# A change to a kernel

A Trainium2 kernel in raw Bass. Each change is traced through the code before it is run; then its result is given, and at the end why.

## The inputs

From the reference program:

~~~python
D_MODEL = 1024
BATCH = 1
SEQ = 512
DEPTH = 2
HEAD_DIM = 64
EPS = 1e-6
NEG_INF = -1e30
A_HEADS = 8
A_BRANCHES = ((128, 1), (512, 4), (2048, 16))
T5_BUCKETS = 32
T5_MAX_DIST = 1024
B_HEADS = 8
B_Q_RANK = 768
B_KV_RANK = 256
B_NOPE = 64
B_ROPE = 32
B_V = 64
ROPE_BASE = 10000.0
ATTN_BLOCK = 128
C_GROUPS = 8
C_GROUP_W = 64
C_CHUNK = 128
C_WIDTH = C_GROUPS * C_GROUP_W
D_HEADS = 8
GRID_W = 64
NA_ROWS = 8
NA_COLS = 16
FFN_HIDDEN = -(-8 * D_MODEL // (3 * 256)) * 256
A_WIDTH = A_HEADS * HEAD_DIM
D_WIDTH = D_HEADS * HEAD_DIM
EVEN_IN = 3 * A_WIDTH + B_Q_RANK + B_KV_RANK + B_ROPE
EVEN_MIX = A_WIDTH + B_HEADS * B_V
ODD_IN = 2 * C_WIDTH + 3 * D_WIDTH
ODD_MIX = C_WIDTH + D_WIDTH
N_EVEN = (DEPTH + 1) // 2
N_ODD = DEPTH // 2
CTX_LEN = 256
DN_HEADS = 4
DN_DK = 128
DN_DV = 128
DN_CHUNK = 64
DN_CONV_W = 3
QK_W = DN_HEADS * DN_DK
V_W = DN_HEADS * DN_DV
QKV_W = 2 * QK_W + V_W
POOL_WINDOWS = (2, 4, 8, 16)
POOL_GROUP = D_MODEL // 8
SC_CONV_W = 3
def setup_inputs(seed=0):
    out = dict(first_inputs(seed))
    for name, value in second_inputs(seed + 1).items():
        if name != "x":
            out[name + "_2"] = value
    return out
def setup_inputs(seed=0):
    import zlib
    import numpy as np
    out = dict(_drawn_inputs(seed))
    spreads = {}
    factors = {'ev_q_gain': 8.0,
     'ev_kv_gain': 6.069,
     'od_rpb': 2.822,
     'ctx_2': 17.897,
     'c_ctx_2': 54.745,
     'norm_mix_2': 3.924,
     'norm_ffn_2': 6.821,
     'norm_final_2': 7.325,
     'dn_a_log_2': 3.828,
     'dn_norm_2': 8.0}
    for name, (base, spread) in spreads.items():
        noise = np.random.default_rng([zlib.crc32(name.encode()), seed]).standard_normal(out[name].shape)
        drawn = base * np.exp(spread * noise) if base else spread * noise
        out[name] = __import__('jax').numpy.asarray(drawn.astype(out[name].dtype))
    for name, factor in factors.items():
        out[name] = (out[name] * factor).astype(out[name].dtype)
    return out
~~~

## The kernel

This version passes the check below. Parts that the changes do not touch are left out, as marked.

~~~python
import math
from contextlib import ExitStack
import numpy as np
import concourse.bass as bass
from concourse import mybir
from concourse.alu_op_type import AluOpType as ALU
F32 = mybir.dt.float32
ACT = mybir.ActivationFunctionType
AX = mybir.AxisListType
P = 128
SEQ, D, CTX = 512, 1024, 256
KT = D // P
TT = SEQ // P
HD = 64
# ... lines 15 to 18 left out
HEADS = 8
PAIRS = HEADS // 2
Q_RANK, KV_RANK, ROPE = 768, 256, 32
QT, KVT = Q_RANK // P, KV_RANK // P
MLA_SCALE = (HD + ROPE) ** -0.5
GRID, NA_COLS = 64, 16
TABLE_W = 896
ROWS7 = 15
DN_HEADS, DK, CHUNK = 4, 128, 64
EXPERTS, CAP, DE = 16, 64, 512
ET = DE // P
ADA_T = 6 * KT
# ... lines 31 to 33 left out
        self.sem, self.before = handle, 0
class Steps:
    def __init__(self, signal, names, rounds=1, unit=1):
        self.sem, self.start, self.unit = signal.sem, signal.before, unit
        self.index = {n: i + 1 for i, n in enumerate(names)}
        self.per_round = len(names)
        signal.before += rounds * len(names) * unit
    def at(self, name, r=0):
        return (r * self.per_round + self.index[name]) * self.unit + self.start
class Core:
    def __init__(self, nc, ctx):
        self.nc, self.ctx, self.buffers = nc, ctx, 0
        self.bank = ctx.enter_context(nc.psum_tensor("bank", [P, 8, 512], F32))
        self.pe, self.act, self.dve, self.pool, self.pe1, self.act1, self.dve1 = (
            Signal(ctx.enter_context(nc.semaphore(f"{n}_steps")))
            for n in ("pe", "act", "dve", "pool", "pe1", "act1", "dve1"))
        self.load = [Signal(ctx.enter_context(nc.semaphore(f"load{i}"))) for i in range(8)]
        self.store = Signal(ctx.enter_context(nc.semaphore("store")))
        self.spread = Signal(ctx.enter_context(nc.semaphore("tables_spread")))
    def sb(self, stack, name, shape, dtype=F32):
        self.buffers += 1
        return stack.enter_context(self.nc.sbuf_tensor(f"{name}_{self.buffers}", shape, dtype))
# ... lines 56 to 82 left out
def norm_stage(k, src, tiles, tok, gain, dst, scale=None, shift=None):
# ... lines 84 to 87 left out
    with ExitStack() as stack:
# ... lines 89 to 93 left out
        with k.nc.Block(no_gpsimd_drain=True) as block:
            @block.scalar
            def _(a):
# ... lines 97 to 101 left out
                if shift is not None:
                    for t in range(tiles):
                        a.wait_ge(dve.sem, dve.at(f"out{t}"))
                        a.activation(dst[:, t, :], dst[:, t, :], ACT.Identity,
                                     bias=shift[:, t:t + 1]).then_inc(act.sem, 1)
# ... lines 107 to 134 left out
def feature_stage(k, weights, kt, ntiles, src, take, parts=1, tok=SEQ):
    rounds = ntiles // 2
    width = parts * kt * P
    landed = [Steps(k.load[s], ["tile"], rounds, 16) for s in range(2)]
# ... lines 139 to 141 left out
    with ExitStack() as stack:
        ring = k.sb(stack, "weight_ring", [P, 2, width])
# ... lines 144 to 209 left out
def token_stage(k, weights, kt, src, take, halves=1):
    landed = Steps(k.load[0], ["panel"], unit=16)
    names = [f"tile{t}{h}" for t in range(TT) for h in range(halves)]
    pe, act = Steps(k.pe, names), Steps(k.act, names)
    with ExitStack() as stack:
        panel = k.sb(stack, "panel", [P, kt, halves * 512])
# ... lines 216 to 221 left out
                pe_.wait_ge(landed.sem, landed.at("panel"))
# ... lines 223 to 234 left out
        for rows, view in views(h):
# ... lines 236 to 242 left out
    pe, dve = Steps(k.pe, ["bias"]), Steps(k.dve, ["half0", "half1"])
# ... lines 244 to 270 left out
                v.wait_ge(pe.sem, pe.at("bias"))
# ... lines 272 to 275 left out
def rpb_table_stage(k, rpb, scratch):
    arrived = Steps(k.load[0], ["in"], unit=16)
    dve = Steps(k.dve, ["zero", "table"])
    rows, cols = HEADS * ROWS7, 2 * NA_COLS - 1
    with ExitStack() as stack:
        raw = k.sb(stack, "rpb_raw", [rows, cols])
        wide = k.sb(stack, "rpb_wide", [rows, P])
        with k.nc.Block(no_gpsimd_drain=True) as block:
            @block.sync
            def _(sp):
# ... lines 286 to 291 left out
                spread_tables(k, sp, lambda h: [(slice(g * GRID, (g + 1) * GRID), bass.AP(
                    scratch.tensor, h * ROWS7 * P + g * P, steps)) for g in range(2)])
            @block.vector
            def _(v):
                v.memset(wide[:, :], 0.0).then_inc(dve.sem, 1)
                v.wait_ge(dve.sem, dve.at("zero"))
                v.wait_ge(arrived.sem, arrived.at("in"))
                v.tensor_scalar(wide[:, 48:48 + cols], raw[:, :], 8.0, None, ALU.mult).then_inc(dve.sem, 1)
# ... lines 300 to 307 stand in the diff
    pool = Steps(k.pool, ["masked0", "masked1"], PAIRS)
    with ExitStack() as stack:
        q_plain = k.sb(stack, "q_plain", [P, SEQ])
        q_pair = k.sb(stack, "q_pair", [P, SEQ])
        k_pair = k.sb(stack, "k_pair", [P, SEQ])
# ... lines 313 to 319 stand in the diff
        with k.nc.Block(no_gpsimd_drain=True) as block:
            @block.sync
            def _(sp):
                sp.wait_ge(k.spread.sem, k.spread.before)
                with sp.Fori(0, PAIRS) as r:
                    for s in range(2):
                        sp.wait_ge(dve.sem, dve.at(f"biased{s}{TT - 1}", r - 1))
                        sp.dma_start(table[:, s, :], k.tables[bass.ds(2 * r + s, 1), :, :]
                                     .rearrange("o p w -> p (o w)")).then_inc(tables[s].sem, 16)
            @block.gpsimd
            def _(g):
                if mask is None:
                    g.sem_inc(pool.sem, 2 * PAIRS)
                    return
                with g.Fori(0, PAIRS) as r:
                    for s in range(2):
                        g.wait_ge(tables[s].sem, tables[s].at("table", r))
                        both = table[:, s, :].rearrange("p (m c) -> p m c", c=GRID)
                        g.tensor_tensor(both, both, mask.unsqueeze(1).to_broadcast([P, TABLE_W // GRID, GRID]),
                                        ALU.add).then_inc(pool.sem, 1)
            @block.tensor
# ... lines 341 to 367 stand in the diff
                    for s, t in heads:
                        a.wait_ge(dve.sem, dve.at(f"biased{s}{t}", r))
                        a.activation(prob[:, s, t, :], prob[:, s, t, :], ACT.Exp, bias=neg_max[:, s, t:t + 1],
                                     scale=-1.0, accum_out=den[:, s, t:t + 1]).then_inc(act.sem, 1)
                    for s, t in heads:
                        a.wait_ge(dve.sem, dve.at(f"rden{s}", r))
                        a.activation(prob[:, s, t, :], prob[:, s, t, :], ACT.Copy,
                                     scale=rden[:, s, t:t + 1]).then_inc(act.sem, 1)
# ... lines 376 to 382 stand in the diff
                    v.tensor_copy(q_pair[:, :], q_plain[:, ::-1])
                    v.tensor_copy(v_pair[:, :, :], v_tok[:, :, bass.ds(P * r, P)]).then_inc(dve.sem, 1)
                    for s, t in heads:
                        if t == 0 and mask is None:
                            v.wait_ge(tables[s].sem, tables[s].at("table", r))
                        if t == 0 and mask is not None:
# ... lines 389 to 395 stand in the diff
                    for s in range(2):
# ... lines 397 to 408 stand in the diff
    pe = Steps(k.pe, [f"key{n}" for n in range(4)] + [f"value{t}" for t in range(TT)])
    act = Steps(k.act, [f"value{t}" for t in range(TT)])
    dve = Steps(k.dve, ["cos", "sin", "rope0", "rope1"] + [f"key{n}" for n in range(4)])
    with ExitStack() as stack:
# ... lines 413 to 415 left out
        with k.nc.Block(no_gpsimd_drain=True) as block:
# ... lines 417 to 440 left out
            def _(v):
# ... lines 442 to 444 left out
                for s in range(2):
                    v.tensor_tensor(k_heads[64:96, s, :], rot[64:96, 0, :], rot[64:96, 1, :],
                                    ALU.add).then_inc(dve.sem, 1)
# ... lines 448 to 450 left out
def latent_attention_stage(k, w_uq, c_q, key_T, k_heads, v_tok, out, first):
# ... lines 452 to 458 stand in the diff
                + [f"weight{s}{t}" for s, t in heads], PAIRS)
    with ExitStack() as stack:
        ring = k.sb(stack, "uq_ring", [P, 2, QT * P])
        q_heads = k.sb(stack, "q_heads", [96, 2, SEQ])
# ... lines 463 to 469 stand in the diff
        rden = k.sb(stack, "rden", [P, 2, TT])
        with k.nc.Block(no_gpsimd_drain=True) as block:
            @block.sync
            def _(sp):
                with sp.Fori(0, PAIRS) as r:
                    for s in range(2):
                        sp.wait_ge(pe.sem, pe.at(f"query{s}", r - 1))
                        sp.dma_start(ring[:, s, :], w_uq[bass.ds(2 * r + s, 1), :, :]
                                     .rearrange("o p w -> p (o w)")).then_inc(landed[s].sem, 16)
            @block.tensor
            def _(pe_):
                with pe_.Fori(0, PAIRS) as r:
                    for s in range(2):
                        pe_.wait_ge(landed[s].sem, landed[s].at("tile", r))
# ... lines 484 to 488 left out
                        for c in range(QT):
                            last = pe_.matmul(k.bank[:, 6, :], ring[:, s, c * P:(c + 1) * P], c_q[:, c, :],
# ... lines 491 to 499 left out
                    for s in range(2):
                        pe_.wait_ge(act.sem, act.at(f"weight{s}{TT - 1}", r))
                        for c in range(TT):
                            n = s * TT + c
                            if n >= 2:
                                pe_.wait_ge(dve.sem, dve.at(f"turned{(n - 2) // TT}{(n - 2) % TT}", r))
                            for t in range(TT):
# ... lines 507 to 517 stand in the diff
                    for s in range(2):
                        a.wait_ge(pe.sem, pe.at(f"query{s}", r))
                        a.activation(q_heads[0:HD, s, :], k.bank[0:HD, 6, :], ACT.Copy).then_inc(act.sem, 1)
                        a.wait_ge(dve.sem, dve.at(f"neg{s}", r))
                        for t in range(TT):
                            a.activation(prob[:, s, t, :], k.bank[:, t, :], ACT.Exp, bias=neg_max[:, s, t:t + 1],
                                         scale=MLA_SCALE, accum_out=den[:, s, t:t + 1]).then_inc(act.sem, 1)
                    for s, t in heads:
                        a.wait_ge(dve.sem, dve.at(f"rden{s}", r))
                        a.activation(prob[:, s, t, :], prob[:, s, t, :], ACT.Copy,
                                     scale=rden[:, s, t:t + 1]).then_inc(act.sem, 1)
# ... lines 529 to 535 stand in the diff
                    for s in range(2):
                        v.wait_ge(pe.sem, pe.at(f"query{s}", r))
# ... lines 538 to 542 left out
                        v.tensor_tensor(q_heads[64:96, s, :], rot[64:96, 0, :], rot[64:96, 1, :],
                                        ALU.add).then_inc(dve.sem, 1)
                        for t in range(TT):
                            v.wait_ge(pe.sem, pe.at(f"score{s}{t}", r))
# ... lines 547 to 551 left out
                    for s in range(2):
                        v.wait_ge(act.sem, act.at(f"exp{s}{TT - 1}", r))
                        v.reciprocal(rden[:, s, :], den[:, s, :]).then_inc(dve.sem, 1)
# ... lines 555 to 564 stand in the diff
    pe, dve = Steps(k.pe, ["tile"]), Steps(k.dve, ["tile"])
    cols = rows.stop - rows.start
    with ExitStack() as stack:
        tile = k.sb(stack, "small_tile", [P, kt, cols])
        with k.nc.Block(no_gpsimd_drain=True) as block:
            @block.sync
            def _(sp):
                sp.dma_start(tile[:, :, :], weights).then_inc(landed.sem, 16)
            @block.tensor
            def _(pe_):
                pe_.wait_ge(landed.sem, landed.at("tile"))
                for c in range(kt):
                    last = pe_.matmul(k.bank[rows, 0, :], tile[:, c, :], src[:, c, :], start=(c == 0), stop=(c == kt - 1))
                last.then_inc(pe.sem, 1)
            @block.vector
            def _(v):
                v.wait_ge(pe.sem, pe.at("tile"))
                v.tensor_copy(dst, k.bank[rows, 0, :]).then_inc(dve.sem, 1)
# ... lines 583 to 660 left out
        feature_stage(k, w_gu, KT, FT, h, SwiGlu(hidden), parts=2)
        feature_stage(k, w_down, FT, KT, hidden, AddTo(x))
def first_block(k, x, h, a):
    vec = k.vec
    with ExitStack() as stack:
# ... lines 666 to 686 left out
        ffn(k, x, h, vec["norm_ffn0"], a["gu0"], a["down0"])
        norm_stage(k, x, KT, SEQ, vec["norm_mix1"], h)
        rpb_table_stage(k, a["od_rpb"], k.rpb_scratch)
        with ExitStack() as inner:
# ... lines 691 to 695 left out
        with ExitStack() as inner:
# ... lines 697 to 701 left out
            table_attention_stage(k, raw, v_tok, k.col_mask, mix, 4)
        feature_stage(k, a["od_out"], KT, KT, mix, AddTo(x))
# ... lines 704 to 727 stand in the diff
                             ACT.Sigmoid).then_inc(act.sem, 1)
# ... lines 729 to 764 stand in the diff
    silu = finish == "silu"
    dve = Steps(k.dve, [f"tap{j}_{t}" for j in range(3) for t in range(n)] + ([] if silu else [f"gate{t}" for t in range(n)]))
    act = Steps(k.act, [f"silu{t}" for t in range(n)] if silu else [])
    with k.nc.Block(no_gpsimd_drain=True) as block:
        @block.vector
        def _(v):
            for j in range(3):
                for t in range(n):
# ... lines 773 to 775 left out
                    else:
                        v.wait_ge(dve.sem, dve.at(f"tap{j - 1}_{t}"))
                        v.scalar_tensor_tensor(out[:, t, :], raw[:, t, j:j + width], tap, out[:, t, :],
                                               ALU.mult, ALU.add).then_inc(dve.sem, 1)
# ... lines 780 to 803 left out
    for name, before, part in (("rest_high", "power", ln2_high), ("rest", "rest_high", math.log(2.0) - ln2_high)):
# ... lines 805 to 817 left out
def gates_stage(k, w_gates, h, dm, beta_rows, gam_rows, beta_col, gam_col):
    landed = Steps(k.load[0], ["in"], unit=16)
    pe = Steps(k.pe, ["gates", "turned"])
# ... lines 821 to 825 left out
    with ExitStack() as stack:
# ... lines 827 to 832 left out
        before = k.sb(stack, "sums_before", [8, 2, BLOCKS])
        with k.nc.Block(no_gpsimd_drain=True) as block:
# ... lines 835 to 854 left out
            def _(a):
                a.wait_ge(pe.sem, pe.at("gates"))
# ... lines 857 to 859 left out
                for n, (at, tok) in enumerate(pieces):
                    last = a.activation(t["shifted"][:, at:at + tok], k.bank[0:8, 2 + n, 0:tok], ACT.Identity,
                                        bias=k.vec["dt_bias"][0:8, :])
# ... lines 863 to 865 left out
                a.wait_ge(dve.sem, dve.at("one"))
# ... lines 867 to 876 left out
                v.tensor_scalar(t["one"], t["exp"], 1.0, None, ALU.add).then_inc(dve.sem, 1)
# ... lines 878 to 880 left out
                v.tensor_scalar(t["same"], t["back"], 0.0, None, ALU.is_equal).then_inc(dve.sem, 1)
# ... lines 882 to 889 left out
                v.tensor_tensor(t["same"], t["same"], t["exp"], ALU.mult).then_inc(dve.sem, 1)
# ... lines 891 to 923 left out
                v.wait_ge(pe.sem, pe.at("turned"))
                v.tensor_copy(beta_col[:, :, :], k.bank[:, 4, 0:48].rearrange("p (j r) -> p j r", r=8))
                v.tensor_copy(gam_col[:, :, :], k.bank[:, 5, 0:48].rearrange("p (j r) -> p j r", r=8)).then_inc(dve.sem, 1)
def qk_norm_stage(k, dm, qkv):
# ... lines 928 to 931 left out
    pe = Steps(k.pe, ["sums"] + [f"broad{i}_{p}" for i, p in broad])
    dve = Steps(k.dve, ["inverse", "scaled"] + [f"unit{i}_{p}" for i, p in broad])
    with ExitStack() as stack:
# ... lines 935 to 937 left out
        with k.nc.Block(no_gpsimd_drain=True) as block:
# ... lines 939 to 942 left out
                a.wait_ge(pe.sem, pe.at("sums"))
# ... lines 944 to 947 left out
            def _(pe_):
                pe_.wait_ge(act.sem, act.at(f"square{n - 1}"))
                for p, (at, tok) in enumerate(pieces):
                    heads = range(n) if p == 0 else range(DN_HEADS, n)
# ... lines 952 to 977 left out
def delta_stage(k, dm, qkv, beta_rows, gam_rows, beta_col, gam_col, state, out, ntiles, col0, row0):
# ... lines 979 to 996 left out
    with ExitStack() as stack:
# ... lines 998 to 1007 left out
        A, B, C, D_ = ([k.bank[:, 4 * d + i, :] for d in range(2)] for i in range(4))
        with k.nc.Block(no_gpsimd_drain=True) as block:
            @block.tensor
            def _(pe_):
                with pe_.Fori(0, ntiles) as r:
# ... lines 1013 to 1024 left out
                        pe_.wait_ge(dve[d].sem, dve[d].at("last", r))
# ... lines 1026 to 1062 left out
                    for i in range(2):
# ... lines 1064 to 1074 left out
                        for d in range(2):
                            rows = slice(order[d][i] * CHUNK, (order[d][i] + 1) * CHUNK)
                            pe_.wait_ge(dve[d].sem, dve[d].at(f"w{i}", r))
                            for hh in range(H):
                                c = slice(hh * P, (hh + 1) * P)
                                if full:
                                    to = D_[d][:, hh * P + rows.start:hh * P + rows.stop]
# ... lines 1082 to 1091 left out
                        a.wait_ge(pe[d].sem, pe[d].at("gates", r))
# ... lines 1093 to 1102 left out
            def _(v):
                def done(d, name, r):
                    v.wait_ge(dve[d].sem, dve[d].at(name, r))
                with v.Fori(0, ntiles) as r:
# ... lines 1107 to 1119 left out
                        v.wait_ge(pe[d].sem, pe[d].at("gates", r))
# ... lines 1121 to 1163 left out
                    for i in range(2):
                        for d in range(2):
                            rows = slice(order[d][i] * CHUNK, (order[d][i] + 1) * CHUNK)
# ... lines 1167 to 1190 left out
def even_output_stage(k, dm, o, z, pool, w_pool, out):
    rows, lead = SEQ // GRID, 8
    wide = GRID + 2 * lead
    landed = Steps(k.load[0], ["in"], unit=16)
# ... lines 1195 to 1198 left out
    with ExitStack() as stack:
# ... lines 1200 to 1204 left out
        sums = k.sb(stack, "sums", [P, 2, rows, wide])
        diff = k.sb(stack, "pool_diff", [P, 4, SEQ])
        with k.nc.Block(no_gpsimd_drain=True) as block:
# ... lines 1208 to 1228 left out
            def _(v):
# ... lines 1230 to 1234 left out
                for g in range(4):
                    v.wait_ge(dve.sem, dve.at(f"pad{g}"))
                    src = padded[:, g, :, :]
                    for j in range(g + 1):
                        half = 2 ** j // 2
# ... lines 1240 to 1269 left out
def route_stage(k, router, h, aff, slot_rows, slot_col, h_tok):
    landed = Steps(k.load[0], ["in"], unit=16)
# ... lines 1272 to 1274 left out
    rounds = CAP // 8
    dve = Steps(k.dve, ["max", "shifted", "sum", "rden", "aff", "aff_T"]
                + [f"{n}{i}" for i in range(rounds) for n in ("best", "taken")] + ["chosen", "count", "numbered", "slot", "col"])
    with ExitStack() as stack:
# ... lines 1279 to 1289 left out
        with k.nc.Block(no_gpsimd_drain=True) as block:
# ... lines 1291 to 1325 left out
            def _(v):
# ... lines 1327 to 1348 left out
                v.tensor_tensor_scan(count[:, :], k.ones[0:EXPERTS, 0:1].to_broadcast([EXPERTS, SEQ]), chosen[:, :], 0.0,
                                     ALU.mult, ALU.add).then_inc(dve.sem, 1)
# ... lines 1351 to 1353 left out
                v.tensor_scalar(slot_rows[:, :], count[:, :], -1.0, None, ALU.add).then_inc(dve.sem, 1)
                v.wait_ge(pe.sem, pe.at("slot_T"))
# ... lines 1356 to 1364 stand in the diff
        ring = k.sb(stack, "expert_ring", [P, 6, 4096])
        sel = k.sb(stack, "select", [P, TT, 2, CAP])
        tok_T = k.sb(stack, "tokens_T", [P, KT, P])
        gate = k.sb(stack, "affinity", [P, 1])
        hid = k.sb(stack, "hidden", [P, DE])
        hid_T = k.sb(stack, "hidden_T", [P, ET, P])
        with k.nc.Block(no_gpsimd_drain=True) as block:
# ... lines 1372 to 1380 stand in the diff
            def _(pe_):
                with pe_.Fori(0, rounds) as r:
# ... lines 1383 to 1392 left out
                        last = pe_.matmul(k.bank[:, 2, 0:EXPERTS], sel[:, t, :, :].rearrange("p e c -> p (e c)"),
                                          aff[:, t, :], start=(t == 0), stop=(t == TT - 1))
# ... lines 1395 to 1406 stand in the diff
                        last = pe_.transpose(k.bank[:, 5, f * P:(f + 1) * P], hid[:, f * P:(f + 1) * P], k.ident)
                    last.then_inc(pe.sem, 1)
                    pe_.wait_ge(dve.sem, dve.at("turned", r))
# ... lines 1410 to 1429 stand in the diff
            @block.vector
            def _(v):
                with v.Fori(0, rounds) as r:
                    v.wait_ge(pe.sem, pe.at("affinity", r - 1))
                    for t in range(TT):
                        last = v.tensor_tensor(sel[:, t, :, :], k.slot.unsqueeze(1).to_broadcast([P, 2, CAP]),
                                               slot_col[:, t, bass.ds(2 * r, 2)].unsqueeze(2).to_broadcast([P, 2, CAP]),
                                               ALU.is_equal)
                    last.then_inc(dve.sem, 1)
                    v.wait_ge(pe.sem, pe.at("gather0", r))
                    v.tensor_copy(tok_T[:, 0:4, :], k.bank[:, 0, :].rearrange("p (c n) -> p c n", c=4)).then_inc(dve.sem, 1)
                    v.wait_ge(pe.sem, pe.at("affinity", r))
                    v.wait_ge(act.sem, act.at("y1", r - 1))
                    for e in range(2):
# ... lines 1444 to 1455 stand in the diff
def combine_stage(k, pair_pick, slot_rows, y, gate, x):
    rounds = EXPERTS // 2
    landed = Steps(k.load[0], ["in"], unit=16)
    pe = Steps(k.pe, [f"slots{r}" for r in range(rounds)] + [f"sum{c}" for c in range(KT)])
    dve = Steps(k.dve, [f"select{r}" for r in range(rounds)] + [f"sum{c}" for c in range(KT)])
    with ExitStack() as stack:
        pick = k.sb(stack, "pair_pick", [EXPERTS, rounds, P])
        sel_T = k.sb(stack, "select_T", [P, rounds, SEQ])
        with k.nc.Block(no_gpsimd_drain=True) as block:
            @block.sync
            def _(sp):
                sp.dma_start(pick[:, :, :], pair_pick).then_inc(landed.sem, 16)
            @block.tensor
            def _(pe_):
                pe_.wait_ge(landed.sem, landed.at("in"))
# ... lines 1471 to 1492 left out
    norm_stage(k, x, KT, SEQ, gain, h, scale=mod[:, 32:40], shift=mod[:, 24:32])
# ... lines 1494 to 1528 left out
        at, n = offsets(DELTA)
# ... lines 1530 to 1584 left out
def more_constants():
    at, n = offsets(DELTA)
# ... lines 1587 to 1591 left out
    for d in range(2):
        row, col = (i, j) if d == 0 else (j, i)
# ... lines 1594 to 1596 left out
    same = i // CHUNK == j // CHUNK
# ... lines 1598 to 1644 left out
    at, out = 0, {}
# ... lines 1646 to 1660 left out
        k.ident, k.ones, k.rope, k.eps = const["ident"], const["ones"], const["rope"], const["eps"]
# ... lines 1662 to 1677 left out
    at, n = offsets(CONSTANTS)
# ... lines 1679 to 1703 left out
def tiles(w, width=P):
    kk, n = w.shape
    return w.reshape(kk // P, P, n // width, width).transpose(2, 1, 0, 3).reshape(n // width, P, kk // P * width)
def panel(w):
    return w.reshape(w.shape[0] // P, P, -1).transpose(1, 0, 2)
def column(v, rows=P):
# ... lines 1710 to 1771 left out
~~~

## The check

Each version is built for the chip and then run in the instruction-level simulator with its race detector on. The run must end, and the outputs must be finite and agree with the reference within bounds. A version can fail by a data race, a semaphore race, a deadlock, NaN or inf, wrong values, a read of memory that it has not written, or a refusal by the build. The simulator fills memory that was never written with NaN and refuses most reads of bytes that still belong to an earlier tile.

## Change 1, to the kernel above

~~~diff
--- before.py
+++ after.py
@@ -300,8 +300,8 @@
 def table_attention_stage(k, qk, v_tok, mask, out, first):
     tables = [Steps(k.load[s], ["table"], PAIRS, 16) for s in range(2)]
     heads = [(s, t) for s in range(2) for t in range(TT)]
-    pe = Steps(k.pe, [f"score{s}{t}" for s, t in heads]
-               + [n for s in range(2) for n in [f"turn{s}{t}" for t in range(TT)] + [f"out{s}"]], PAIRS)
+    pe = Steps(k.pe, [f"score{s}{t}" for t in range(TT) for s in range(2)]
+               + [f"turn{s}{t}" for s, t in heads] + ["out"], PAIRS)
     dve = Steps(k.dve, ["plain", "staged"] + [f"biased{s}{t}" for s, t in heads]
                 + [n for s in range(2) for n in [f"rden{s}"] + [f"turned{s}{t}" for t in range(TT)]] + ["out"], PAIRS)
     act = Steps(k.act, [f"exp{s}{t}" for s, t in heads] + [f"weight{s}{t}" for s, t in heads], PAIRS)
@@ -313,7 +313,7 @@
         v_pair = k.sb(stack, "v_pair", [P, TT, P])
         table = k.sb(stack, "table", [P, 2, TABLE_W])
         prob = k.sb(stack, "prob", [P, 2, TT, SEQ])
-        prob_T = k.sb(stack, "prob_T", [P, TT, SEQ])
+        prob_T = k.sb(stack, "prob_T", [P, 2, TT, SEQ])
         neg_max = k.sb(stack, "neg_max", [P, 2, TT])
         den = k.sb(stack, "den", [P, 2, TT])
         rden = k.sb(stack, "rden", [P, 2, TT])
@@ -341,27 +341,26 @@
             def _(pe_):
                 with pe_.Fori(0, PAIRS) as r:
                     pe_.wait_ge(dve.sem, dve.at("staged", r))
-                    for s, t in heads:
-                        if s == 1:
-                            pe_.wait_ge(dve.sem, dve.at(f"biased0{t}", r))
-                        rows = slice(s * HD, (s + 1) * HD)
-                        pe_.matmul(k.bank[:, t, :], q_pair[rows, t * P:(t + 1) * P], k_pair[rows, :],
-                                   start=True, stop=True).then_inc(pe.sem, 1)
+                    for t in range(TT):
+                        for s in range(2):
+                            rows = slice(s * HD, (s + 1) * HD)
+                            pe_.matmul(k.bank[:, s * TT + t, :], q_pair[rows, t * P:(t + 1) * P], k_pair[rows, :],
+                                       start=True, stop=True).then_inc(pe.sem, 1)
                     for s in range(2):
                         pe_.wait_ge(act.sem, act.at(f"weight{s}{TT - 1}", r))
                         for c in range(TT):
-                            n = s * TT + c
-                            if n >= 3:
-                                pe_.wait_ge(dve.sem, dve.at(f"turned{(n - 3) // TT}{(n - 3) % TT}", r))
+                            if s == 1:
+                                pe_.wait_ge(dve.sem, dve.at(f"turned0{c}", r))
                             for t in range(TT):
-                                last = pe_.transpose(k.bank[:, 4 + n % 3, t * P:(t + 1) * P],
+                                last = pe_.transpose(k.bank[:, c, t * P:(t + 1) * P],
                                                      prob[:, s, t, c * P:(c + 1) * P], k.ident)
                             last.then_inc(pe.sem, 1)
-                        for c in range(TT):
-                            pe_.wait_ge(dve.sem, dve.at(f"turned{s}{c}", r))
+                    for c in range(TT):
+                        pe_.wait_ge(dve.sem, dve.at(f"turned1{c}", r))
+                        for s in range(2):
                             last = pe_.matmul(k.bank[s * HD:(s + 1) * HD, 7, :], v_pair[:, c, s * HD:(s + 1) * HD],
-                                              prob_T[:, c, :], start=(c == 0), stop=(c == TT - 1))
-                        last.then_inc(pe.sem, 1)
+                                              prob_T[:, s, c, :], start=(c == 0), stop=(c == TT - 1))
+                    last.then_inc(pe.sem, 1)
             @block.scalar
             def _(a):
                 with a.Fori(0, PAIRS) as r:
@@ -376,7 +375,7 @@
             @block.vector
             def _(v):
                 with v.Fori(0, PAIRS) as r:
-                    v.wait_ge(pe.sem, pe.at("out1", r - 1))
+                    v.wait_ge(pe.sem, pe.at("out", r - 1))
                     v.tensor_copy(q_plain[:, :], qk[:, bass.ds(r, 1), :]).then_inc(dve.sem, 1)
                     v.tensor_copy(k_pair[:, :], qk[:, bass.ds(PAIRS + r, 1), :])
                     v.wait_ge(dve.sem, dve.at("plain", r))
@@ -389,7 +388,7 @@
                             v.wait_ge(pool.sem, pool.at(f"masked{s}", r))
                         v.wait_ge(pe.sem, pe.at(f"score{s}{t}", r))
                         v.nop(nofuse=True)
-                        v.tensor_tensor_reduce(prob[:, s, t, :], k.bank[:, t, :],
+                        v.tensor_tensor_reduce(prob[:, s, t, :], k.bank[:, s * TT + t, :],
                                                table[:, s, t * P:t * P + SEQ],
                                                -(HD ** -0.5), BIG, ALU.add, ALU.min,
                                                neg_max[:, s, t:t + 1]).then_inc(dve.sem, 1)
@@ -397,12 +396,9 @@
                         v.wait_ge(act.sem, act.at(f"exp{s}{TT - 1}", r))
                         v.reciprocal(rden[:, s, :], den[:, s, :]).then_inc(dve.sem, 1)
                         for c in range(TT):
-                            n = s * TT + c
                             v.wait_ge(pe.sem, pe.at(f"turn{s}{c}", r))
-                            if s == 1:
-                                v.wait_ge(pe.sem, pe.at("out0", r))
-                            v.tensor_copy(prob_T[:, c, :], k.bank[:, 4 + n % 3, :]).then_inc(dve.sem, 1)
-                    v.wait_ge(pe.sem, pe.at("out1", r))
+                            v.tensor_copy(prob_T[:, s, c, :], k.bank[:, c, :]).then_inc(dve.sem, 1)
+                    v.wait_ge(pe.sem, pe.at("out", r))
                     v.tensor_copy(out[:, bass.ds(r + first, 1), :], k.bank[:, 7, ::-1]).then_inc(dve.sem, 1)
 def latent_kv_stage(k, wk, wv, latent, key_T, v_tok, pe_raw, k_heads):
     arrived = [Steps(k.load[i], ["in"], unit=16) for i in range(2)]
@@ -452,7 +448,7 @@
     landed = [Steps(k.load[s], ["tile"], PAIRS, 16) for s in range(2)]
     heads = [(s, t) for s in range(2) for t in range(TT)]
     pe = Steps(k.pe, [n for s in range(2) for n in [f"query{s}"] + [f"score{s}{t}" for t in range(TT)]]
-               + [n for s in range(2) for n in [f"turn{s}{t}" for t in range(TT)] + [f"out{s}"]], PAIRS)
+               + [f"turn{s}{t}" for s, t in heads] + ["out"], PAIRS)
     dve = Steps(k.dve, ["staged"] + [n for s in range(2) for n in [f"cos{s}", f"sin{s}", f"rope{s}", f"max{s}", f"neg{s}"]]
                 + [n for s in range(2) for n in [f"rden{s}"] + [f"turned{s}{t}" for t in range(TT)]] + ["out"], PAIRS)
     act = Steps(k.act, [n for s in range(2) for n in [f"plain{s}"] + [f"exp{s}{t}" for t in range(TT)]]
@@ -463,7 +459,7 @@
         rot = k.sb(stack, "rot", [P, 2, SEQ])
         v_pair = k.sb(stack, "v_pair", [P, TT, P])
         prob = k.sb(stack, "prob", [P, 2, TT, SEQ])
-        prob_T = k.sb(stack, "prob_T", [P, TT, SEQ])
+        prob_T = k.sb(stack, "prob_T", [P, 2, TT, SEQ])
         row_max = k.sb(stack, "row_max", [P, 2, TT])
         neg_max = k.sb(stack, "neg_max", [P, 2, TT])
         den = k.sb(stack, "den", [P, 2, TT])
@@ -507,11 +503,12 @@
                                 last = pe_.transpose(k.bank[:, 4 + n % 2, t * P:(t + 1) * P],
                                                      prob[:, s, t, c * P:(c + 1) * P], k.ident)
                             last.then_inc(pe.sem, 1)
-                        for c in range(TT):
-                            pe_.wait_ge(dve.sem, dve.at(f"turned{s}{c}", r))
+                    for c in range(TT):
+                        pe_.wait_ge(dve.sem, dve.at(f"turned1{c}", r))
+                        for s in range(2):
                             last = pe_.matmul(k.bank[s * HD:(s + 1) * HD, 7, :], v_pair[:, c, s * HD:(s + 1) * HD],
-                                              prob_T[:, c, :], start=(c == 0), stop=(c == TT - 1))
-                        last.then_inc(pe.sem, 1)
+                                              prob_T[:, s, c, :], start=(c == 0), stop=(c == TT - 1))
+                    last.then_inc(pe.sem, 1)
             @block.scalar
             def _(a):
                 with a.Fori(0, PAIRS) as r:
@@ -529,7 +526,7 @@
             @block.vector
             def _(v):
                 with v.Fori(0, PAIRS) as r:
-                    v.wait_ge(pe.sem, pe.at("out1", r - 1))
+                    v.wait_ge(pe.sem, pe.at("out", r - 1))
                     for s in range(2):
                         v.tensor_copy(k_heads[0:HD, s, :], key_T[s * HD:(s + 1) * HD, bass.ds(r, 1), :])
                     v.tensor_copy(v_pair[:, :, :], v_tok[:, :, bass.ds(P * r, P)]).then_inc(dve.sem, 1)
@@ -555,10 +552,8 @@
                         for c in range(TT):
                             n = s * TT + c
                             v.wait_ge(pe.sem, pe.at(f"turn{s}{c}", r))
-                            if s == 1:
-                                v.wait_ge(pe.sem, pe.at("out0", r))
-                            v.tensor_copy(prob_T[:, c, :], k.bank[:, 4 + n % 2, :]).then_inc(dve.sem, 1)
-                    v.wait_ge(pe.sem, pe.at("out1", r))
+                            v.tensor_copy(prob_T[:, s, c, :], k.bank[:, 4 + n % 2, :]).then_inc(dve.sem, 1)
+                    v.wait_ge(pe.sem, pe.at("out", r))
                     v.tensor_copy(out[:, bass.ds(r + first, 1), :], k.bank[:, 7, :]).then_inc(dve.sem, 1)
 def small_feature_stage(k, weights, kt, src, dst, rows):
     landed = Steps(k.load[0], ["tile"], unit=16)
@@ -704,24 +699,25 @@
     ffn(k, x, h, vec["norm_ffn1"], a["gu1"], a["down1"])
     norm_stage(k, x, KT, SEQ, vec["final_gain"], x)
 def modulation_stage(k, weights, bias, out):
-    rounds = ADA_T // 4 // 2
-    landed = [Steps(k.load[s], ["panel"], rounds, 16) for s in range(2)]
+    strips, strip = 4, 32
+    rounds = ADA_T // 4 // strips
+    landed = [[Steps(k.load[2 * s + g], ["panel"], 1 if g else 2, 16) for g in range(2)] for s in range(strips)]
     act = Steps(k.act, ["sigmoid"])
     product = Steps(k.dve1, ["silu"])
-    pe = Steps(k.pe, ["panel0", "panel1"], rounds)
-    dve = Steps(k.dve, ["row0", "row1"], rounds)
-    with ExitStack() as stack:
-        ring = k.sb(stack, "panel_ring", [P, 2, KT * 512])
+    pe = Steps(k.pe, ["panels"], rounds)
+    dve = Steps(k.dve, ["rows"], rounds)
+    with ExitStack() as stack:
+        ring = k.sb(stack, "panel_ring", [P, 2, strips, KT * 512])
         cond = k.sb(stack, "silu_cond", [P, KT, 2])
-        rows = k.sb(stack, "mod_rows", [2, ADA_T * P])
+        rows = k.sb(stack, "mod_rows", [P, rounds, 512])
         with k.nc.Block(no_gpsimd_drain=True) as block:
             @block.sync
             def _(sp):
-                with sp.Fori(0, rounds) as r:
-                    for s in range(2):
-                        sp.wait_ge(pe.sem, pe.at(f"panel{s}", r - 1))
-                        sp.dma_start(ring[:, s, :], weights[bass.ds(2 * r + s, 1), :, :]
-                                     .rearrange("o p w -> p (o w)")).then_inc(landed[s].sem, 16)
+                for r in range(rounds):
+                    if r >= 2:
+                        sp.wait_ge(pe.sem, pe.at("panels", r - 2))
+                    for s in range(strips):
+                        sp.dma_start(ring[:, r % 2, s, :], weights[strips * r + s, :, :]).then_inc(landed[s][r % 2].sem, 16)
             @block.scalar
             def _(a):
                 a.activation(cond[:, :, :], k.vec["cond"].rearrange("p (t c) -> p t c", c=2),
@@ -729,36 +725,46 @@
             @block.tensor
             def _(pe_):
                 pe_.wait_ge(product.sem, product.at("silu"))
-                with pe_.Fori(0, rounds) as r:
-                    for s in range(2):
-                        pe_.wait_ge(landed[s].sem, landed[s].at("panel", r))
-                        pe_.wait_ge(dve.sem, dve.at(f"row{s}", r - 1))
-                        for t in range(KT):
-                            last = pe_.matmul(k.bank[0:2, s, :], cond[:, t, :], ring[:, s, t * 512:(t + 1) * 512],
+                for r in range(rounds):
+                    if r >= 2:
+                        pe_.wait_ge(dve.sem, dve.at("rows", r - 2))
+                    for t in range(KT):
+                        for s in range(strips):
+                            if t == 0:
+                                pe_.wait_ge(landed[s][r % 2].sem, landed[s][r % 2].at("panel", r // 2))
+                            last = pe_.matmul(k.bank[s * strip:s * strip + 2, r % 2, :], cond[:, t, :],
+                                              ring[:, r % 2, s, t * 512:(t + 1) * 512],
                                               start=(t == 0), stop=(t == KT - 1))
-                        last.then_inc(pe.sem, 1)
+                    last.then_inc(pe.sem, 1)
             @block.vector
             def _(v):
                 v.wait_ge(act.sem, act.at("sigmoid"))
                 v.tensor_tensor(cond[:, :, :], cond[:, :, :], k.vec["cond"].rearrange("p (t c) -> p t c", c=2),
                                 ALU.mult).then_inc(product.sem, 1)
-                with v.Fori(0, rounds) as r:
-                    for s in range(2):
-                        v.wait_ge(pe.sem, pe.at(f"panel{s}", r))
-                        v.tensor_copy(rows[:, bass.ds(r * 1024 + s * 512, 512)], k.bank[0:2, s, :]).then_inc(dve.sem, 1)
+                for r in range(rounds):
+                    v.wait_ge(pe.sem, pe.at("panels", r))
+                    for s in range(strips):
+                        at = s * strip
+                        last = v.tensor_copy(rows[at:at + 2, r, :], k.bank[at:at + 2, r % 2, :])
+                    last.then_inc(dve.sem, 1)
         turned, added = Steps(k.pe, ["turned"]), Steps(k.dve, ["added"])
         with k.nc.Block(no_gpsimd_drain=True) as block:
             @block.tensor
             def _(pe_):
                 for n in range(ADA_T):
-                    last = pe_.transpose(k.bank[:, 0, 2 * n:2 * n + 2], rows[:, n * P:(n + 1) * P], k.ident[0:2, 0:2])
+                    r, s, c = n // 16, n // 4 % strips, n % 4
+                    at = s * strip
+                    last = pe_.transpose(k.bank[:, s, 2 * n:2 * n + 2], rows[at:at + 2, r, c * P:(c + 1) * P],
+                                         k.ident[at:at + 2, at:at + 2])
                 last.then_inc(turned.sem, 1)
             @block.vector
             def _(v):
                 v.wait_ge(turned.sem, turned.at("turned"))
-                cols = k.bank[:, 0, 0:2 * ADA_T].rearrange("p (n c) -> p c n", c=2)
-                for c in range(2):
-                    last = v.tensor_tensor(out[:, c, :], cols[:, c, :], bias, ALU.add)
+                for s in range(strips):
+                    cols = k.bank[:, s, 0:2 * ADA_T].rearrange("p (r n j c) -> p c n r j", r=rounds, n=strips, c=2)
+                    to = [t.rearrange("p (r n j) -> p n r j", r=rounds, n=strips)[:, s] for t in (bias, out[:, 0, :], out[:, 1, :])]
+                    for c in range(2):
+                        last = v.tensor_tensor(to[1 + c], cols[:, c, s], to[0], ALU.add)
                 last.then_inc(added.sem, 1)
 def conv_stage(k, raw, taps, out, width, finish, gate=None):
     n = raw.shape[1]
@@ -1356,9 +1362,9 @@
                 v.tensor_copy(slot_col[:, :, :], k.bank[:, 2, 0:TT * EXPERTS].rearrange("p (t e) -> p t e", e=EXPERTS)).then_inc(dve.sem, 1)
 def experts_stage(k, w_gate, w_up, w_down, aff, slot_col, h_tok, y):
     rounds = EXPERTS // 2
-    kinds = ["gate0", "gate1", "up0", "up1", "down0", "down1"]
+    kinds = ["gates", "ups", "downs"]
     landed = [Steps(k.load[i], ["in"], rounds, 16) for i in range(6)]
-    pe = Steps(k.pe, ["gather0", "gather1", "affinity"] + kinds[0:4] + ["turn", "down0", "down1"], rounds)
+    pe = Steps(k.pe, ["gather0", "gather1", "affinity", "gates", "ups", "turn", "downs"], rounds)
     act = Steps(k.act, ["tokens1", "silu", "y1"], rounds)
     dve = Steps(k.dve, ["select", "tokens0", "affinity", "hidden", "turned", "y0"], rounds)
     with ExitStack() as stack:
@@ -1372,9 +1378,9 @@
             @block.sync
             def _(sp):
                 with sp.Fori(0, rounds) as r:
-                    for i, kind in enumerate(kinds):
+                    for i in range(6):
                         w = (w_gate, w_up, w_down)[i // 2]
-                        sp.wait_ge(pe.sem, pe.at(kind, r - 1))
+                        sp.wait_ge(pe.sem, pe.at(kinds[i // 2], r - 1))
                         sp.dma_start(ring[:, i, :], w[bass.ds(2 * r + i % 2, 1), :, :]
                                      .rearrange("o p w -> p (o w)")).then_inc(landed[i].sem, 16)
             @block.tensor
@@ -1395,12 +1401,13 @@
                     last.then_inc(pe.sem, 1)
                     pe_.wait_ge(dve.sem, dve.at("tokens0", r))
                     pe_.wait_ge(act.sem, act.at("tokens1", r))
-                    for i, kind in enumerate(kinds[0:4]):
-                        e = i % 2
-                        pe_.wait_ge(landed[i].sem, landed[i].at("in", r))
+                    for j, kind in enumerate(("gates", "ups")):
+                        for e in range(2):
+                            pe_.wait_ge(landed[2 * j + e].sem, landed[2 * j + e].at("in", r))
                         for c in range(KT):
-                            last = pe_.matmul(k.bank[e * CAP:(e + 1) * CAP, 3 + i // 2, :], tok_T[:, c, e * CAP:(e + 1) * CAP],
-                                              ring[:, i, c * DE:(c + 1) * DE], start=(c == 0), stop=(c == KT - 1))
+                            for e in range(2):
+                                last = pe_.matmul(k.bank[e * CAP:(e + 1) * CAP, 3 + j, :], tok_T[:, c, e * CAP:(e + 1) * CAP],
+                                                  ring[:, 2 * j + e, c * DE:(c + 1) * DE], start=(c == 0), stop=(c == KT - 1))
                         last.then_inc(pe.sem, 1)
                     pe_.wait_ge(dve.sem, dve.at("hidden", r))
                     for f in range(ET):
@@ -1410,20 +1417,21 @@
                     pe_.wait_ge(act.sem, act.at("y1", r - 1))
                     for e in range(2):
                         pe_.wait_ge(landed[4 + e].sem, landed[4 + e].at("in", r))
-                        for half in range(2):
-                            for f in range(ET):
-                                at = f * D + half * 512
+                    for half in range(2):
+                        for f in range(ET):
+                            at = f * D + half * 512
+                            for e in range(2):
                                 last = pe_.matmul(k.bank[e * CAP:(e + 1) * CAP, 6 + half, :], hid_T[:, f, e * CAP:(e + 1) * CAP],
                                                   ring[:, 4 + e, at:at + 512], start=(f == 0), stop=(f == ET - 1))
-                        last.then_inc(pe.sem, 1)
+                    last.then_inc(pe.sem, 1)
             @block.scalar
             def _(a):
                 with a.Fori(0, rounds) as r:
                     a.wait_ge(pe.sem, pe.at("gather1", r))
                     a.activation(tok_T[:, 4:8, :], k.bank[:, 1, :].rearrange("p (c n) -> p c n", c=4), ACT.Copy).then_inc(act.sem, 1)
-                    a.wait_ge(pe.sem, pe.at("gate1", r))
+                    a.wait_ge(pe.sem, pe.at("gates", r))
                     a.activation(hid[:, :], k.bank[:, 3, :], ACT.Silu).then_inc(act.sem, 1)
-                    a.wait_ge(pe.sem, pe.at("down1", r))
+                    a.wait_ge(pe.sem, pe.at("downs", r))
                     a.wait_ge(dve.sem, dve.at("affinity", r))
                     a.activation(y[:, bass.ds(r, 1), 512:1024].rearrange("p o n -> p (o n)"), k.bank[:, 7, :], ACT.Copy,
                                  scale=gate[:, 0:1]).then_inc(act.sem, 1)
@@ -1444,12 +1452,12 @@
                         rows = slice(e * CAP, (e + 1) * CAP)
                         last = v.tensor_copy(gate[rows, :], k.bank[rows, 2, bass.ds(2 * r + e, 1)])
                     last.then_inc(dve.sem, 1)
-                    v.wait_ge(pe.sem, pe.at("up1", r))
+                    v.wait_ge(pe.sem, pe.at("ups", r))
                     v.wait_ge(act.sem, act.at("silu", r))
                     v.tensor_tensor(hid[:, :], k.bank[:, 4, :], hid[:, :], ALU.mult).then_inc(dve.sem, 1)
                     v.wait_ge(pe.sem, pe.at("turn", r))
                     v.tensor_copy(hid_T[:, :, :], k.bank[:, 5, :].rearrange("p (f n) -> p f n", f=ET)).then_inc(dve.sem, 1)
-                    v.wait_ge(pe.sem, pe.at("down1", r))
+                    v.wait_ge(pe.sem, pe.at("downs", r))
                     v.wait_ge(dve.sem, dve.at("affinity", r))
                     v.tensor_scalar(y[:, bass.ds(r, 1), 0:512].rearrange("p o n -> p (o n)"), k.bank[:, 6, :], gate[:, 0:1],
                                     None, ALU.mult).then_inc(dve.sem, 1)
~~~

### Trace

1. Hunks in order.
 - Table attention, names: `pe` becomes score0t/score1t alternating, eight turns, one `out` (17 per round, was 18).
 - Table attention, PE: scores go to bank `s * TT + t`, turns to bank `c`, value products to bank 7 after all turns. `prob_T` gains an s axis.
 - Table attention, DVE: waits on `out`, reads the new banks.
 - Latent attention: same late value product; turns stay in banks 4 and 5. `pe` is 10 + 8 + 1 = 19 per round.
 - Modulation: 4 strips, 3 unrolled rounds, ring `[P, 2, 4, 4096]`, `rows [P, 3, 512]`, load semaphores 0 to 7, banks 0 and 1, then transposes into banks 0 to 3 and a rearranged add.
 - Experts: six weight steps become `gates`, `ups`, `downs`; e becomes the inner loop.

2. Table names against issue. The loop `for t … for s` increments 00, 10, 01, 11, … as the list has it: score00 is 1, score10 is 2, score03 is 7, score13 is 8. Turns follow as 9 to 16, issued s outer and c inner; `out` is 17. Counts agree per round, and PAIRS rounds give 68. DVE's wait for score0t needs value 2t+1, which passes after the matmul named.

3. Table scores now lack the `biased0{t}` wait. Can bank 4+t overwrite a live score? Score (1,t) has its own bank, so that wait guarded nothing further. Row tiles: s=0 uses rows 0-63 and s=1 rows 64-127. The Trainium skill's PSUM page forbids different row tiles writing one bank at once; banks t and 4+t never meet.

4. Can round r+1 scores hit banks still read? PE waits `staged` r+1. On DVE that increment follows `tensor_copy(out…, k.bank[:, 7, ::-1])` of round r, and all turned copies. Every bank is free. Round 0 starts after the previous block.

5. Turns into bank c, r=0, s=0: PE waits `weight03`. ACT reaches the weights after all eight exps, each behind `biased{s}{t}`, so all eight score banks have been read. For s=1, bank c holds turn0c, and `dve.at(f"turned0{c}")` is waited for first. Bank 7 is written only after `turned10`, long after biased13. DVE may be copying bank 1 while PE writes bank 7: different banks.

6. Cycle check for the table stage. DVE: rden0 needs exp03; turned00..03 need turn00..03, which need weight03, which needs rden0. Then rden1 needs exp13 (already done), weight1 follows, and turn1c needs turned0c (done). PV needs turned1c; DVE's `out` wait then ends. No cycle.

7. PV accumulation. For c=0..3 and s=0,1, bank 7 partitions 0-63 and 64-127 are two open groups. Does the second `start=True` clear the first? The zero region is bank × quadrants written: quadrants 0-1 against 2-3. Independent, and the skill states that different column tiles may share a bank. `prob_T[:, 0, c]` was written at turned0c, before turned1c in DVE order. The final `last` is s=1, c=3, and matmuls complete in program order. Rewriting `prob_T` in r+1 comes after DVE's wait for `out` r.

8. Latent. For n=4, s=1 c=0: bank 4, waits turned02; n=7 waits turned11. DVE no longer waits out0 before turned1c, but writes `prob_T[:, 1, c]`, a separate slot. PE reaches PV after turn13, waits turned1c, and `out` is the last step. Next-round writes of `v_pair` wait `out` r-1. For r=0 that is start exactly. Parts of lines 484-499 and 538-551 are left out; names they could need on `dve` and `act` are unchanged. Bank 7 is not a turn or query bank.

9. Modulation counts. ADA_T = 48, so rounds = 48/4/4 = 3. Semaphore index 2s+g reaches 7 of 8. Even parity has r=0,2 (two steps), odd r=1 (one): waits `r // 2` give 0, 0, 1, i.e. start+16, start+16, start+32. The r=2 DMA on load[2s] is issued after `panels` 0, whose matmuls waited the first full 16; no two in flight share a semaphore. It rewrites ring slot 0 after its readers ended. Panel 4r+s covers 0..11, twelve `[128, 4096]` panels, matching the destination.

10. Modulation matmuls: `k.bank[s * strip:s * strip + 2, r % 2, :]` starts at 0, 32, 64, 96, M=2, K=128. Four groups are interleaved with t outer; each `start` clears its own quadrant of the bank. Is 96 legal? The tensor engine page gives 0/32/64/96 as tile starts and a measured 4×4 packing. Whether the builder adds a stricter check is not printed. r=2 returns to bank 0 behind `rows` 0; meanwhile DVE may read bank 1. No collision.

11. Modulation DVE: four copies, partitions at..at+2 on both sides, increment on the fourth. VectorE is strict FIFO, and each copy changes start quadrant, so it is held until the earlier ones finish. The increment covers all four. In round 2 nothing overwrites `rows`, since r indexes it.

12. Transposes: n=0 gives r=0, s=0, c=0; n=21 gives r=1, s=1, c=1; n=47 gives r=2, s=3, c=3. Panel 4r+s, column c·128 is feature (16r+4s+c)·128 = n·128: right. Input and `ident[at:at+2, at:at+2]` start on the same partition, and the block is a diagonal identity. Only written partitions of `rows` are read. Could four row tiles share a bank? Row tile s always writes bank s, so no.

13. The add: 96 = 3·4·4·2 columns, j inferred as 4; `cols[:, c, s]` is p, r, j at column 2(16r+4s+j)+c, just the columns bank s received. `bias` and `out` split 48 as 3·4·4 and take the same s. Shapes `[128, 3, 4]` agree; one PSUM input, one SBUF. No unwritten column is read. The first block's end must order `rows` and banks 0-1 before these transposes, as no semaphore does; that barrier is the block's, not printed.

14. Space. Ring 131072 + rows 6144 + cond 64 = 137280 bytes, formerly 57408. About 75 KB of the usable 208 KiB is left for what lives around it. Experts needs 108548 of its own, with `y` at 32768 and token rows 16384 presumably live too. The caller is left out, so the total cannot be formed; nothing printed points to an overflow. `prob_T` adds 8 KiB in stages much smaller than experts.

15. Experts PE: j=0 waits landed 0 and 1, then c=0..7 with e inner, banks 3 and 4, halves 0-63 and 64-127; ring index 2j+e matches i. Downs wait landed 4 and 5, banks 6 and 7, ring 4+e. Groups sit in separate quadrant pairs. Steps order gather0, gather1, affinity, gates, ups, turn, downs equals issue.

16. Experts waits. SP's slots 0,1 / 2,3 / 4,5 wait gates / ups / downs of r-1, each after the slot's last reader. Bank 3 is rewritten after PE waited `hidden`, behind `silu`. Bank 7 is behind `y1` r-1; bank 6's y0 precedes the `turned` r that PE waits for. SP issues all six loads of round r before waiting on round r's steps, so no cycle. No old name survives in printed lines.

17. Weighing. No printed fault. Riskiest is the modulation stage: the new start at partition 96 and the 128 KiB ring, which rest on the tile-start rule and on unseen space. The riskiest reused memory, bank c in the table stage, is closed by `pe_.wait_ge(dve.sem, dve.at(f"turned0{c}", r))`. The forecast is a pass, with a build refusal the main alternative.

Verdict before the run: it passes the check (chance of passing: 80 in 100).

### Result

The version passed the check. It also gave the right result on a Trainium2 chip.

## Why change 1 passed

A near version failed with a data race:

~~~text
PsumBankConflict: PSUM bank conflict (core 0): PE WRITE(bank) and the earlier PE WRITE(bank) both use PSUM bank 0, partitions 0-31, and nothing orders them: the earlier instruction is PE instruction #2326 and engine PE is only synchronized with PE instructions through #2322. PSUM collision: two Tensor Engine matmuls from different row tiles (stationary operands at SBUF partitions 0 and 32, tiling mode 32x128) write the same PSUM bank quadrant (partitions 0-127 and 0-127) without ordering. The PE array runs different row tiles of one tiling mode concurrently; on trn2 this is NRT error 1004 (PSUM_COLLISION) at 4 or more fp32 columns per matmul and silently wrong sums at 1-2 columns.
[cut]
~~~

From that version to this one:

~~~diff
--- before.py
+++ after.py
@@ -755,5 +755,5 @@
                     r, s, c = n // 16, n // 4 % strips, n % 4
                     at = s * strip
-                    last = pe_.transpose(k.bank[:, 0, 2 * n:2 * n + 2], rows[at:at + 2, r, c * P:(c + 1) * P],
+                    last = pe_.transpose(k.bank[:, s, 2 * n:2 * n + 2], rows[at:at + 2, r, c * P:(c + 1) * P],
                                          k.ident[at:at + 2, at:at + 2])
                 last.then_inc(turned.sem, 1)
@@ -761,7 +761,9 @@
             def _(v):
                 v.wait_ge(turned.sem, turned.at("turned"))
-                cols = k.bank[:, 0, 0:2 * ADA_T].rearrange("p (n c) -> p c n", c=2)
-                for c in range(2):
-                    last = v.tensor_tensor(out[:, c, :], cols[:, c, :], bias, ALU.add)
+                for s in range(strips):
+                    cols = k.bank[:, s, 0:2 * ADA_T].rearrange("p (r n j c) -> p c n r j", r=rounds, n=strips, c=2)
+                    to = [t.rearrange("p (r n j) -> p n r j", r=rounds, n=strips)[:, s] for t in (bias, out[:, 0, :], out[:, 1, :])]
+                    for c in range(2):
+                        last = v.tensor_tensor(to[1 + c], cols[:, c, s], to[0], ALU.add)
                 last.then_inc(added.sem, 1)
 def conv_stage(k, raw, taps, out, width, finish, gate=None):
~~~

The weakest place is the second block of `modulation_stage`. `rows` now holds the four strips at partitions 0, 32, 64 and 96. Each transpose therefore takes its operands from `rows[at:at + 2, …]` and `k.ident[at:at + 2, at:at + 2]`, in row tile s. In the starting kernel `rows` was `[2, ADA_T * P]`: all 48 transposes used row tile 0, so one bank was safe.

The near version kept bank 0 for every strip. Its first change of row tile is from n=3 (s=0) to n=4 (s=1). That matches the message's stationary partitions 0 and 32; PE instruction #2326 is likely the n=3 transpose. The rule is in the message and on the PSUM page of the Trainium skill: different row tiles of one tiling mode run concurrently and may not write one bank quadrant unordered. Issue order on one queue does not supply that order.

`k.bank[:, s, 2 * n:2 * n + 2]` gives row tile s bank s alone, so no two row tiles meet. The add follows with `cols = k.bank[:, s, 0:2 * ADA_T]` and the split r, n, j, which reads only the columns that bank received.

Each transpose writes 2 fp32 columns. By the message that is the range of silently wrong sums on a chip; the near version on a chip is not run.

The trace in hindsight. The forecast was right. Step 12 decided it: it asked "Could four row tiles share a bank?" and closed with "Row tile s always writes bank s, so no", exactly the line that separates the near version. Step 13 closed the matching reads.



Step 17 ranked the start at partition 96 and the ring above this hazard. The result settles both open doubts: the build accepted partition 96 and found room for the 137280 bytes of step 14, whose total with the caller rested on left-out lines. The block boundary in step 13 and the start of round 0 in step 4 were assumed; the pass is consistent with them, though their code is not printed.

To carry over. When rows that a transpose or matmul reads are spread over partitions 0, 32, 64 and 96, check that unordered writes from different row tiles go to different PSUM banks, and that the evacuation reads each bank's own columns.
